# A change to a kernel

A Trainium2 kernel in raw Bass. Each change is traced through the code before it is run; then its result is given, and at the end why.

## The inputs

From the reference program:

~~~python
D_MODEL = 1024
BATCH = 1
SEQ = 512
DEPTH = 1
MEM_LEN = 256
N_HEADS_MLA = 8
QK_NOPE_DIM = 64
QK_ROPE_DIM = 32
QK_HEAD_DIM = QK_NOPE_DIM + QK_ROPE_DIM
V_HEAD_DIM = 64
Q_LORA_RANK = 3 * D_MODEL // 8
KV_LORA_RANK = D_MODEL // 4
MLA_WIDTH = N_HEADS_MLA * V_HEAD_DIM
CONV_WIDTH = D_MODEL // 2
CONV_K = 3
N_HEADS_MEM = 4
MEM_HEAD_DIM = 128
MEM_WIDTH = N_HEADS_MEM * MEM_HEAD_DIM
N_BRANCH = 3
ROPE_BASE = 10000.0
Q_BLOCK = 128
EPS = 1e-6
IN_SIZES = (Q_LORA_RANK, KV_LORA_RANK, QK_ROPE_DIM,
            CONV_WIDTH, CONV_WIDTH, CONV_WIDTH,
            MEM_WIDTH,
            MLA_WIDTH, CONV_WIDTH, MEM_WIDTH,
            N_BRANCH * D_MODEL)
IN_WIDTH = sum(IN_SIZES)
HEAD_DIM = 64
N_FOX_HEADS = 8
N_DIL_HEADS = 8
FOX_WIDTH = N_FOX_HEADS * HEAD_DIM
DIL_WIDTH = N_DIL_HEADS * HEAD_DIM
MIX_WIDTH = FOX_WIDTH + DIL_WIDTH
IN_WIDTH_2 = 3 * FOX_WIDTH + N_FOX_HEADS + 3 * DIL_WIDTH
DILATION_PATTERNS = ((128, 1), (512, 4), (2048, 16))
RMS_EPS = 1e-6
def setup_inputs(seed=0):
    out = dict(first_inputs(seed))
    for name, value in second_inputs(seed + 1).items():
        if name != "x":
            out[name + "_2"] = value
    return out
def setup_inputs(seed=0):
    import zlib
    import numpy as np
    out = dict(_drawn_inputs(seed))
    spreads = {}
    factors = {'q_norm_g': 5.464,
     'kv_norm_g': 4.503,
     'q_head_g': 5.471,
     'k_head_g': 5.435,
     'mem_norm_g': 4.305,
     'mem_q_g': 5.167,
     'mem_k_g': 5.284,
     'conv_b': 3.089,
     'norm1_g_2': 4.041,
     'b_forget_2': 50.408,
     'norm2_g_2': 2.898}
    for name, (base, spread) in spreads.items():
        noise = np.random.default_rng([zlib.crc32(name.encode()), seed]).standard_normal(out[name].shape)
        drawn = base * np.exp(spread * noise) if base else spread * noise
        out[name] = __import__('jax').numpy.asarray(drawn.astype(out[name].dtype))
    for name, factor in factors.items():
        out[name] = (out[name] * factor).astype(out[name].dtype)
    return out
~~~

## The kernel

This version passes the check below. Parts that the changes do not touch are left out, as marked.

~~~python
from contextlib import ExitStack
import numpy as np
import concourse.bass as bass
from concourse import mybir
F32 = mybir.dt.float32
F32R = mybir.dt.float32r
BF16 = mybir.dt.bfloat16
U32 = mybir.dt.uint32
I32 = mybir.dt.int32
ALU = mybir.AluOpType
ACT = mybir.ActivationFunctionType
AX = mybir.AxisListType
P = 128
D = 1024
KD = D // P
T = 512
TB = T // P
MEM = 256
MB = MEM // P
HEADS = 8
QL, KVL = 3, 2
NOPE, ROPE = 64, 32
QKD = NOPE + ROPE
HALF = ROPE // 2
DH = 64
# ... lines 26 to 28 left out
TOPK = 16
NT = 128
# ... lines 31 to 36 stand in the diff
PEER_HEADS = 8
NKEYS = 128
NEG = -1e30
BIG = 3.0e38
# ... lines 41 to 47 left out
CN = {}
# ... lines 49 to 55 left out
LOADS = []
PROJ = []
STEPS = []
TEMPS = {}
POST_OF = []
def build_schedule():
# ... lines 62 to 104 left out
    L = load("uv", 0, KVL * 512)
    for tb in range(TB):
# ... lines 107 to 110 left out
        key = {"qm": "mq", "mk": "mk"}[pairs[n][0]] + str(pairs[n][1]) if n >= 0 else None
# ... lines 112 to 119 left out
        for tb in range(MB):
# ... lines 121 to 137 left out
        for qb in range(TB):
# ... lines 139 to 190 left out
        for kb in range(MB):
            columns(a, kb)
        for kb in range(MB):
# ... lines 194 to 199 left out
    for f in range(KD):
        for b in range(3):
            n1 = tile("r", 3 * f + b, KD, P, True)
            n2 = tile("br", 3 * f + b, 4, P, True)
            post("rb", 3 * f + b, [n1, n2])
# ... lines 205 to 210 stand in the diff
    for g in range(2):
        Ls = [load("v2", 4 * g + c, 1024) for c in range(4)]
        for tb in range(TB):
# ... lines 214 to 222 left out
    for j in range(ATT2):
# ... lines 224 to 240 left out
        STEPS.append(("O", a))
        if j >= 13:
# ... lines 243 to 248 stand in the diff
        tile("wq", i, KD, P)
        if i:
            STEPS.append(("keys", i - 1))
    STEPS.append(("keys", 2 * PEER_HEADS - 1))
SPLIT = ("lat", "kpe", "conv", "gate", "qm", "r", "br", "wo", "qk2", "wo2", "wq")
PHASES = (("x", KD), ("b", 12), ("y", KD), ("x2", KD), ("o", KD), ("h2", KD))
def norm_shape(key):
    if key in ("x", "x2", "h2"):
        return KD, D, T
    if key == "mem":
        return KD, D, MEM
    if key == "ql":
        return QL, QL * P, T
    if key == "kvl":
        return KVL, KVL * P, T
    if key.startswith("mq"):
        return 1, P, T
    if key.startswith("mk"):
        return 1, P, MEM
    return 1, QKD, T
def program(nc, t_in, out):
    build_schedule()
    ctx = ExitStack()
    with ctx:
        def sem(name):
            return ctx.enter_context(nc.semaphore(name))
        LOW = 2 * KD * T + NKEEP + NCOLS + NCOLS % 2 + 640 + 24 + 3 * T + 2 + 2 * T
        HH = LOW + 16384
# ... lines 277 to 282 left out
        blocks = place("blocks", LOW, [SB - LOW], F32)
        TAIL = LOW + 16384 + 4096
        staged = place("staged", LOW, [16384], F32)
        tail = place("tail", TAIL, [SB - TAIL], F32)
        def region(off, n, k=None, of=None):
            at, base = of or ((low, 0) if off < LOW else (blocks, LOW))
            v = at[:, off - base:off - base + n]
            return v if k is None else v.rearrange("p (k n) -> p k n", k=k)
# ... lines 291 to 302 left out
        nmx, rsum, rinv = region(o, 8), region(o + 8, 8), region(o + 16, 8)
        o += 24
        lists_off = o
# ... lines 306 to 311 stand in the diff
        o += 3 * T + 2
        spare_off = o
        o += 2 * T
        assert o == LOW
        NW = 5
# ... lines 317 to 321 left out
        NQ = 3
        sq = region(o, NQ * T, NQ)
# ... lines 324 to 333 left out
        Pb = [region(o, T), region(spare_off, T), region(spare_off + T, T), region(lists_off + T, T)]
# ... lines 335 to 344 left out
        oT = region(o, 12 * T, 12)
# ... lines 346 to 363 left out
        def rt(off, n, k=None):
            return region(TAIL + off, n, k, (tail, TAIL))
        UR = rt(0, 4 * 1024, 4)
        AF = rt(8192, 4 * T, 4)
# ... lines 368 to 386 stand in the diff
        VR = UR
        picked = rt(19856, P)
        rated = rt(19984, P)
        token = rt(20112, 4)
# ... lines 391 to 397 left out
        VA = region(HH + 4096, TB * T).rearrange("p (t h d) -> p t h d", t=TB, h=HEADS)
        VB = region(R1, TB * T).rearrange("p (t h d) -> p t h d", t=TB, h=HEADS)
        mv = region(mv_off, MB * T, MB)
        PT = region(PT_off, 4 * T, 4)
# ... lines 402 to 409 left out
        ident = const[:, CN["ident"]:CN["ident"] + P]
        ones = const[:, CN["ones"]:CN["ones"] + P]
        rot = const[:, CN["rot"]:CN["rot"] + P]
        iota = const[:, CN["iota"]:CN["iota"] + P]
        iota16 = const[:, CN["iota16"]:CN["iota16"] + 16]
        def col(name, i=0, p0=0, p1=P):
            return cols[p0:p1, COLS[name] + i:COLS[name] + i + 1]
        bank = [ctx.enter_context(nc.psum_tensor(f"bank{i}", [P, T], F32)) for i in range(8)]
# ... lines 418 to 423 stand in the diff
        gates = nc.dram_tensor("gates", (NKEYS, P, TD), F32, kind="Internal").ap()
        s_x = [sem(f"x_tiles_{c}_loaded") for c in range(4)]
# ... lines 426 to 433 left out
        s_init2 = sem("second_block_buffers_set")
# ... lines 435 to 438 left out
        s_sq = sem("squares_ready")
        s_squsd = sem("squares_used")
        s_aux = sem("aux_bank_written")
        s_auxfree = [sem("aux_bank0_read"), sem("aux_bank1_read")]
        s_whi = sem("weight_high_parts")
        s_wlo = sem("weight_low_parts")
# ... lines 445 to 451 left out
        s_max = sem("row_maxima_done")
        s_E = sem("exponentials_done")
        s_W = sem("probabilities_normalised")
        s_X = sem("probabilities_transposed")
        s_Ph = sem("probability_high_parts")
        s_ct = sem("counts_transposed")
        s_PV = sem("value_products_done")
        s_O = sem("head_outputs_done")
# ... lines 460 to 466 left out
        s_qs = sem("key_scores_done")
        s_qe = sem("key_scores_copied")
        s_half = sem("halves_sorted")
        s_tk = sem("topk_blocks_done")
# ... lines 471 to 474 left out
        s_ix = sem("gather_lists_ready")
# ... lines 476 to 479 left out
        s_sm = sem("rank_differences_ready")
        s_ex = sem("rank_exponentials_done")
# ... lines 482 to 507 left out
        sq0, n = {}, 0
# ... lines 509 to 512 left out
        auxi, n = {}, 0
        for s in STEPS:
            if s[0] == "norm":
                auxi[("norm", s[1])] = n
                n += 1
            elif s[0] == "rope":
# ... lines 519 to 525 stand in the diff
        pv_no = {s[1:]: i + 1 for i, s in enumerate(x for x in STEPS if x[0] == "PV")}
        rope_no = {s[1:]: i + 1 for i, s in enumerate(x for x in STEPS if x[0] == "rope")}
        O_no = {s[1]: i + 1 for i, s in enumerate(x for x in STEPS if x[0] == "O")}
        post_no = {s[1:3]: s[4] for s in STEPS if s[0] == "post"}
        last_use = {}
        for n, (_, _, loads) in enumerate(PROJ):
# ... lines 532 to 535 left out
        for n, (kind, _, loads) in enumerate(PROJ):
# ... lines 537 to 545 left out
        UNITS = sorted(place_after, key=lambda n: (place_after[n], n))
# ... lines 547 to 673 left out
        def _(pool):
# ... lines 675 to 723 left out
            def element_gathers(g):
                if g:
                    pool.wait_ge(s_el, 64 * g)
                for k in range(4 * g, 4 * g + 4):
                    nc.gpsimd.indirect_dma_start(picked[:, k:k + 1], None, hidden_elements,
# ... lines 729 to 737 stand in the diff
                                                 bass.IndirectOffsetOnAxis(ap=expert_no[tb][:, k:k + 1], axis=0),
                                                 expert_gate[tb][:, k:k + 1], None, compute_op=ALU.add)\
# ... lines 740 to 752 stand in the diff
            for u in range(4):
                pool.wait_ge(s_kept[u], 32 * NS // 4)
# ... lines 755 to 761 left out
        def _(pe):
            mm = nc.tensor.matmul
            def need_aux(i):
                if i >= 2:
                    pe.wait_ge(s_auxfree[i % 2], i // 2)
            def proj(n):
# ... lines 768 to 802 left out
                def tok(lhs, nk, chunk):
                    for k in range(nk):
                        L = loads[k // chunk]
# ... lines 806 to 810 left out
                if kind in SPLIT:
                    last = split(QKD if kind == "kpe" else P, 4 if kind == "br" else KD)
                elif kind == "uq":
                    pe.wait_ge(s_norm, norm_no["ql"])
                    last = run(QL, QKD, lambda k: lat[:, k, :])
                elif kind == "uk":
                    pe.wait_ge(s_norm, norm_no["kvl"])
                    last = run(KVL, NOPE, lambda k: lat[:, QL + k, :])
                elif kind == "uv":
                    pe.wait_ge(s_norm, norm_no["kvl"])
                    last = tok(lambda k: lat[:, QL + k, i * P:(i + 1) * P], KVL, KVL)
                elif kind == "mk":
                    pe.wait_ge(s_norm, norm_no["mem"])
                    last = run(KD, P, lambda k: memT[:, k, :], N=MEM)
                elif kind == "mv":
                    pe.wait_ge(s_norm, norm_no["mem"])
                    last = tok(lambda k: memT[:, k, i * P:(i + 1) * P], KD, 2)
                elif kind == "wf":
                    last = run(KD, 8, normalised)
                elif kind == "v2":
# ... lines 831 to 849 stand in the diff
                pe.wait_ge(s_norm, norm_no[f"{'qk'[which]}{h}"])
                src = (qm1, km1)[which]
                mm(ax[i % 2][0:QKD, :], rot[0:QKD, 0:QKD], src[0:QKD, h % 2, :], start=True, stop=True)\
                    .then_inc(s_aux, 1)
            def operands(a):
                if a < HEADS:
                    return qm1[:, a % 2, :], km1[:, a % 2, :], QKD
                if a < 12:
# ... lines 858 to 871 stand in the diff
                    if a < HEADS:
                        pe.wait_ge(s_rope, rope_no[(a, 1)])
                    elif a < 12:
                        pe.wait_ge(s_norm, norm_no[f"mk{a - HEADS}"])
# ... lines 876 to 882 left out
                N = (qb + 1) * P if a >= 12 else n_keys(a) * P
                last = mm(ps[:, 0:N], q[0:K, qb * P:(qb + 1) * P], k[0:K, 0:N], start=True, stop=(a < 12))
                if 12 <= a < 20:
                    last = mm(ps[:, qb * P:N], idb, msf, start=False, stop=True)
                elif a >= 20:
                    last = mm(ps[:, 0:N], idb, msd[:, T - N:T], start=False, stop=True)
                last.then_inc(s_S, 1)
            def X(a, kb):
# ... lines 891 to 893 left out
                for qb in range(q0(a, kb) // P, TB):
                    last = nc.tensor.transpose(ps[:, qb * P:(qb + 1) * P], Pb[qb][:, kb * P:(kb + 1) * P], ident)
                last.then_inc(s_X, 1)
            def PV(a, kb):
                pe.wait_ge(s_Ph, x_no[(a, kb)])
                if kb == 0 and a > 0:
                    pe.wait_ge(s_O, O_no[a] - 1)
                if kb == 0 and a in (0, HEADS, 12, 20):
                    last_v = {0: ("uv", TB - 1), HEADS: ("mv", MB - 1), 12: ("v2", TB - 1), 20: ("v2", 2 * TB - 1)}[a]
                    pe.wait_ge(s_evac, pi[last_v] + 1)
                c0, nk, slot = q0(a, kb), n_keys(a), (x_no[(a, kb)] - 1) % 4
# ... lines 905 to 913 stand in the diff
                for m in range(4):
                    last = nc.tensor.transpose(ob[:, (3 - m) * P:(4 - m) * P], craw[:, c + m * P:c + (m + 1) * P],
                                               ident)
                last.then_inc(s_ct, 1)
            pe.wait_ge(s_const, 16)
            for s in STEPS:
                if s[0] == "proj":
# ... lines 921 to 926 stand in the diff
                    S(s[1], s[2])
# ... lines 928 to 933 left out
                elif s[0] == "keys":
# ... lines 935 to 938 left out
                    if i >= 4:
                        pe.wait_ge(s_qe, i - 3)
                    for tb in range(TB):
                        last = mm(bank[3 + i % 4][:, tb * P:(tb + 1) * P], pq[:, i % 4, tb * P:(tb + 1) * P],
# ... lines 943 to 977 left out
            for q in range(4):
# ... lines 979 to 986 stand in the diff
                act.wait_ge(s_rc, chain[0])
            def cast():
              act.wait_ge(s_raw, 16)
              act.wait_ge(s_const, 16)
              for dst, name, n in ((msf, "msf", 128), (msd, "msd", 512)):
                c = CN[name] - NKEEP
                nc.scalar.copy(dst, craw[:, c:c + n]).then_inc(s_cast, 1)
              act.wait_ge(s_ct, 1)
              nc.scalar.copy(cnt, ob[:, :]).then_inc(s_cast, 1)
              nc.scalar.copy(idb, ident).then_inc(s_cast, 1)
            def evac(n):
                kind, i, _ = PROJ[n]
# ... lines 999 to 1040 left out
                elif kind == "qk2":
# ... lines 1042 to 1046 left out
                    for u in range(2):
                        ins = A(dst[0:DH, (2 * p + u) % 4, :], ps[u * DH:(u + 1) * DH, :], ACT.Copy, scale=scale)
                    ins.then_inc(s_evac, 1)
                else:
# ... lines 1051 to 1053 left out
                    nc.scalar.copy(pq[:, i % 4, :], ps[:, :]).then_inc(s_evac, 1)
            def high_weights(u):
                kind, _, loads = PROJ[UNITS[u]]
                n = unit_size(u)
                L = loads[0]
# ... lines 1059 to 1061 left out
                nc.scalar.copy(flat(u, 0)[:, 0:n], ring[:, L % NW, 0:n]).then_inc(s_whi, 1)
            def square_summed(j):
                key = max((k for k in sq0 if sq0[k] <= j), key=lambda k: sq0[k])
                if j == sq0[key] + norm_shape(key)[0] - 1:
# ... lines 1066 to 1075 stand in the diff
                        src = xT[:, k, :]
                    elif key == "x2":
                        act.wait_ge(s_post, post_no[("res", k)])
                        src = xT[:, k, :]
                    elif key == "h2":
                        act.wait_ge(s_post, post_no[("res2", k)])
                        src = xT[:, k, :]
                    elif key == "ql":
                        act.wait_ge(s_evac, pi[("lat", k)] + 1)
                        src = lat[:, k, :]
                    elif key == "kvl":
                        act.wait_ge(s_evac, pi[("lat", QL + k)] + 1)
                        src = lat[:, QL + k, :]
                    elif key == "mem":
                        act.wait_ge(s_mem, 16)
                        src = memT[:, k, :]
                    elif key.startswith("mq"):
                        act.wait_ge(s_evac, pi[("qm", int(key[2:]))] + 1)
                        src = mq[:, int(key[2:]), :]
                    elif key.startswith("mk"):
                        act.wait_ge(s_evac, pi[("mk", int(key[2:]))] + 1)
                        src = mkT[:, int(key[2:]), :]
                    else:
                        h = int(key[1:])
                        act.wait_ge(s_evac, pi[("u" + key[0], h)] + 1)
                        src = (qm1 if key[0] == "q" else km1)[0:QKD, h % 2, :]
                    if j >= NQ:
                        square_summed(j - NQ)
                    A(sq[0:rows, j % NQ, 0:N], src, ACT.Square, scale=width ** -0.5).then_inc(s_sq, 1)
# ... lines 1105 to 1111 stand in the diff
                if j > 1:
                    act.wait_ge(s_norm, j - 1)
                r = rs[0:rows, 0:N]
                if key == "x":
                    act.wait_ge(s_par, 16)
                A(r, ax[i % 2][0:rows, 0:N], ACT.Ln, bias=col("eps", 0, 0, rows)).then_inc(s_auxfree[i % 2], 1)
                act.wait_ge(s_auxfree[i % 2], i // 2 + 1)
                A(r, r, ACT.Exp, scale=-0.5).then_inc(s_rs, 1)
            def rope_tables():
                act.wait_ge(s_cos, 1)
                A(sinT[NOPE:QKD, :], rtmp[NOPE:QKD, :], ACT.Sin).then_inc(s_tab, 1)
# ... lines 1123 to 1146 stand in the diff
                A(zsm[0:8, 1, :], zsm[0:8, 1, :], ACT.Ln, bias=1.0).then_inc(s_fch, 1)
            for s in STEPS:
                if s[0] == "proj":
                    evac(s[1])
                    for u in split_after.get(s[1], []):
# ... lines 1152 to 1157 stand in the diff
                    rope_tables()
                elif s[0] == "cast":
# ... lines 1160 to 1166 left out
                elif s[0] == "split":
                    for k in range(s[2], s[3]):
# ... lines 1169 to 1177 left out
                        else:
                            act.wait_ge(s_O, O_no[12 + 2 * k + 1])
                            act.wait_ge(s_proj, pi[("qk2", ATT2 - 1)] + 1)
                        nc.scalar.copy(hh[:, k, :], (yT if s[1] == "y" else oT)[:, k, :]).then_inc(s_hh, 1)
                elif s[0] == "high_h":
                    if s[1] == "x":
                        high_weights(0)
                    for k in range(KD):
# ... lines 1186 to 1189 left out
                        nc.scalar.copy(hh[:, k, :], hT[:, k, :]).then_inc(s_hh, 1)
                    if s[1] == "x":
                        high_weights(1)
# ... lines 1193 to 1201 stand in the diff
                nc.scalar.copy(U2[:, slot % 2, 0].rearrange("p k e -> p (k e)"), UR[:, slot, :]).then_inc(s_uhi, 1)
            def kept_tile(e, slot):
                act.wait_ge(s_hid, e + 1)
                at_least(act, s_kept[slot], (e - slot) * 8)
                A(AF[:, slot, :], bank[slot % 2][:, :], ACT.Gelu).then_inc(s_gelu, 1)
                high_u(e + 2, (slot + 2) % 4)
            def on_chip_tile(e):
                act.wait_ge(s_hid, e + 1)
                A(on_chip[:, e - NS, :], bank[e % 2][:, :], ACT.Gelu).then_inc(s_gelu, 1)
                if e + 2 < NT:
                    high_u(e + 2, (e + 2) % 4)
            high_u(0, 0)
            high_u(1, 1)
# ... lines 1215 to 1228 stand in the diff
                act.wait_ge(s_v[slot], it * 16 + 16)
                at_least(act, s_eo, j - 3)
                nc.scalar.copy(V2[slot // 2][:, slot % 2, 0], VR[:, slot, :]).then_inc(s_vhi, 1)
# ... lines 1232 to 1238 stand in the diff
                    high_v(e + 3 - NT, 0, e + 3 - NT)
                    high_a(e + 3 - NT, e + 3 - NT)
# ... lines 1241 to 1261 left out
        def _(dve):
            V = nc.vector
            chain = [0]
            def link(ins):
                chain[0] += 1
                ins.then_inc(s_d, 1)
                dve.wait_ge(s_d, chain[0])
            ended = {}
            def end(ins, s, name):
                ended[name] = (s, ended.pop(name, (s, 0))[1] + 1)
                ins.then_inc(s, 1)
# ... lines 1273 to 1351 left out
            def rope(h, which):
# ... lines 1353 to 1356 left out
                dve.wait_ge(s_aux, i + 1)
                V.tensor_tensor(rtmp[R, :], ax[i % 2][R, :], sinT[R, :], ALU.mult).then_inc(s_auxfree[i % 2], 1)
# ... lines 1359 to 1369 stand in the diff
                c = 4 * (a % 2) + qb
                p, total, inverse = Pb[qb][:, 0:N], rsum[:, c:c + 1], rinv[:, c:c + 1]
# ... lines 1372 to 1374 left out
                V.tensor_scalar(p, p, inverse, None, ALU.mult).then_inc(s_W, 1)
            def O(a):
                if HEADS <= a < 12:
                    dve.wait_ge(s_PV, pv_no[(a, n_keys(a) - 1)])
                    end(V.tensor_copy(oT[:, a, :], ob[:, :]), s_O, "s_O")
                    return
# ... lines 1381 to 1387 stand in the diff
                e = [ebuf[:, TEMPS[n] % NE, :] for n in ns]
                if kind == "conv":
# ... lines 1390 to 1418 left out
                else:
# ... lines 1420 to 1423 left out
                    V.scalar_tensor_tensor(z1, z, 0.0, z0, ALU.min, ALU.subtract).then_inc(s_fmag, 1)
                    dve.wait_ge(s_fch, 1)
                    link(V.scalar_tensor_tensor(z0, z, 0.0, z1, ALU.min, ALU.subtract))
# ... lines 1427 to 1452 stand in the diff
                elif s[0] == "split":
                    for k in range(s[2], s[3]):
# ... lines 1455 to 1469 left out
                    normalise(s[1], s[2])
                elif s[0] == "O":
# ... lines 1472 to 1515 stand in the diff
                    else:
# ... lines 1517 to 1560 stand in the diff
                dve.wait_ge(s_g[slot], it * 16 + 16)
                V.tensor_tensor(AF[:, slot, 0:TD], hid, GR[:, slot, :], ALU.mult).then_inc(s_act, 1)
                dve.wait_ge(s_vhi, j + 1)
                V.tensor_tensor(V2[slot // 2][:, slot % 2, 1], VR[:, slot, :], V2[slot // 2][:, slot % 2, 0].bitcast(F32),
                                ALU.subtract).then_inc(s_vlo, 1)
# ... lines 1566 to 1568 left out
            def rate(g):
                dve.wait_ge(s_el, g * 64 + 64)
                V.tensor_tensor(rated[:, bass.ds(g * 4, 4)], picked[:, bass.ds(g * 4, 4)],
                                row_gate[:, bass.ds(g * 4, 4)], ALU.mult).then_inc(s_rt, 1)
# ... lines 1573 to 1612 left out
def _tiles(np_, w, cols_per_tile):
    K, F = w.shape
    t = w.reshape(K // 128, 128, F // cols_per_tile, cols_per_tile).transpose(2, 1, 0, 3)
    return np_.ascontiguousarray(t).reshape(F // cols_per_tile, 128, -1)
def _rows(np_, w, per):
    K, F = w.shape
# ... lines 1619 to 1634 left out
    iota = np_.broadcast_to(np_.arange(128, dtype=f), (128, 128))
    iota16 = iota[:, :16]
# ... lines 1637 to 1654 left out
    part = {k: w[:, at[i]:at[i + 1]] for i, k in enumerate(
        ("ql", "kvl", "kpe", "cb", "cc", "cu", "qm", "ga", "gc", "gm", "r"))}
# ... lines 1657 to 1670 left out
    table = _np.concatenate([
        col("norm_g"), col("q_norm_g"), col("kv_norm_g"), pad(a["q_head_g"][0]), pad(a["k_head_g"][0]),
        a["conv_w"][0].reshape(12, 128).T, col("conv_b"), col("mem_norm_g"), col("mem_q_g"), col("mem_k_g"),
        a["b_gate"][0].reshape(3, 8, 128).transpose(1, 0, 2).reshape(24, 128).T, col("norm1_g_2"),
        col("norm2_g_2"), pad(a["b_forget_2"][0]),
        pad(_np.concatenate([_np.zeros(64, _np.float32), invf, invf])),
        _np.full((128, 1), EPS, _np.float32)], axis=1)
# ... lines 1678 to 1706 left out
~~~

## The check

Each version is built for the chip and then run in the instruction-level simulator with its race detector on. The run must end, and the outputs must be finite and agree with the reference within bounds. A version can fail by a data race, a semaphore race, a deadlock, NaN or inf, wrong values, a read of memory that it has not written, or a refusal by the build. The simulator fills memory that was never written with NaN and refuses most reads of bytes that still belong to an earlier tile.

## Change 1, to the kernel above

~~~diff
--- before.py
+++ after.py
@@ -31,6 +31,8 @@
 DENSE = 3
 TD = DENSE * P
 LOWS = 8
+EARLY = 3
+EXP_AT = [2] * EARLY + [2 + LOWS * (i + 1) for i in range(8 - EARLY)]
 NS = 96
 NL = NT - NS
 ROUNDS = NT // 4
@@ -205,6 +207,9 @@
     STEPS.append(("split", "y", 0, KD))
     for f in range(KD):
         post("res", f, [tile("wo", f, KD, P, True)])
+        STEPS.append(("square", "x2", f))
+        if f:
+            STEPS.append(("sum", "x2", f - 1))
     STEPS.append(("norm", "x2"))
     post("forget", 0, [tile("wf", 0, KD, 8, True)])
     STEPS.append(("high_h", "x2"))
@@ -243,6 +248,9 @@
             STEPS.append(("split", "o", *((0, 3), (3, 6), (6, KD))[j - 13]))
     for f in range(KD):
         post("res2", f, [tile("wo2", f, KD, P, True)])
+        STEPS.append(("square", "h2", f))
+        if f:
+            STEPS.append(("sum", "h2", f - 1))
     STEPS.append(("norm", "h2"))
     STEPS.append(("high_h", "h2"))
     for i in range(2 * PEER_HEADS):
@@ -306,6 +314,7 @@
         lists = region(o, 3 * T, 3)
         expert_no = [region(o + 2 * P * tb, P).bitcast(U32) for tb in range(TB)]
         expert_gate = [region(o + 2 * P * tb + P, P) for tb in range(TB)]
+        expert_lists = region(o, 2 * P * TB, TB)
         row_no = expert_no[DENSE]
         row_gate = expert_gate[DENSE]
         hidden_no = region(o + 2 * P * TB, P).bitcast(U32)
@@ -368,19 +377,19 @@
         pq = AF
         GR = rt(10240, 4 * TD, 4)
         sk = rt(12288, 2048, 16)
-        cand = rt(12288, 2048)
-        sc = rt(14336, 4 * T, 4)
-        eq = rt(14336, 2048)
+        cand = rt(14336, 1024)
+        eq = rt(15360, 1024)
+        sc = staged[:, 0:2 * PEER_HEADS * T].rearrange("p (i t) -> p i t", i=2 * PEER_HEADS)
         tva = rt(16384, 1024, 4).rearrange("p t (h k) -> p t h k", h=16)
         tia = rt(17408, 1024, 4).rearrange("p t (h k) -> p t h k", h=16).bitcast(U32)
-        tif = rt(18432, 256)
-        cs = rt(18688, 128, 8)
-        ci = rt(18816, 128, 8).bitcast(U32)
-        ca = rt(18944, 128).bitcast(U32)
-        cbf = rt(19072, 256, 2)
-        sel = rt(19328, 384, 3)
-        ee = rt(19712, 128)
-        es = rt(19840, 16)
+        tif = rt(18432, 128)
+        cs = rt(18560, 64, 4)
+        ci = rt(18624, 64, 4).bitcast(U32)
+        ca = rt(18688, 64).bitcast(U32)
+        cbf = rt(18752, 128, 2)
+        sel = rt(18880, 128, 2)
+        ee = rt(19008, 512, 8)
+        es = rt(19520, 16)
         assert TAIL + 19856 <= SB
         zeros = region(HH + 6144, 4 * TD)
         on_chip = staged[:, :].rearrange("p (e t) -> p e t", e=NL)
@@ -418,6 +427,7 @@
         pj = [bank[0], bank[1]]
         ax = [bank[2], bank[7]]
         scb = [bank[3], bank[4], bank[5]]
+        scb2 = [bank[3], bank[4], bank[5], bank[2], bank[7]]
         ob = bank[6]
         kept = nc.dram_tensor("kept_hidden", (NS, P, TD), F32, kind="Internal").ap()
         last_hidden = nc.dram_tensor("hidden_of_last_block", (NT, P, P), F32, kind="Internal").ap()
@@ -519,7 +529,16 @@
                 auxi[("rope",) + s[1:]] = n
                 n += 1
         tiles = [s for s in STEPS if s[0] in ("S", "X")]
+        first2 = next(i for i, s in enumerate(tiles) if s[1] >= 12)
+        def ring_of(i):
+            if i < first2:
+                return i - 3, scb[i % 3]
+            r = i - first2
+            before = i - 5 if r >= 5 else first2 - 1 - (first2 - 1 - r) % 3 if r < 3 else -1
+            return before, scb2[r % 5]
         tile_no = {s: i for i, s in enumerate(tiles)}
+        tile_bank = {s: ring_of(i)[1] for i, s in enumerate(tiles)}
+        tile_before = {s: ring_of(i)[0] for i, s in enumerate(tiles)}
         s_no = {s[1:]: i + 1 for i, s in enumerate(x for x in tiles if x[0] == "S")}
         x_no = {s[1:]: i + 1 for i, s in enumerate(x for x in tiles if x[0] == "X")}
         w_no = {s[1:]: i + 1 for i, s in enumerate(x for x in STEPS if x[0] == "W")}
@@ -729,9 +748,9 @@
                                                  bass.IndirectOffsetOnAxis(ap=hidden_no[:, k:k + 1], axis=0))\
                         .then_inc(s_el, 16)
             def scatter_head(tb, h):
-                if h == 0:
-                    pool.wait_ge(s_tk, tb + 1)
-                else:
+                if tb == 0:
+                    pool.wait_ge(s_tk, h + 1)
+                if h:
                     pool.wait_ge(s_sc[tb], 16 * TOPK * h)
                 for k in range(TOPK * h, TOPK * (h + 1)):
                     nc.gpsimd.indirect_dma_start(gate_elements,
@@ -740,13 +759,12 @@
                         .then_inc(s_sc[tb], 16)
             gate_elements = gates.rearrange("e p (t o) -> (e p t) o", o=1)
             pool.wait_ge(s_zero, 16 * NKEYS // 4)
-            for i in range(PEER_HEADS + 2 * (DENSE - 1)):
+            for h in range(PEER_HEADS):
                 for tb in range(DENSE):
-                    if 0 <= i - 2 * tb < PEER_HEADS:
-                        scatter_head(tb, i - 2 * tb)
+                    scatter_head(tb, h)
             v_rows = t_in["v"].rearrange("a b d -> (a b) d")
             hidden_elements = last_hidden.rearrange("e p (t o) -> (e p t) o", o=1)
-            pool.wait_ge(s_tk, TB)
+            pool.wait_ge(s_tk, PEER_HEADS)
             pool.wait_ge(s_hid, NT)
             for k in range(4):
                 row_gather(k)
@@ -831,19 +849,19 @@
                     tb = i % TB
                     last = tok(lambda k: hT[:, k, tb * P:(tb + 1) * P], KD, 2)
                 last.then_inc(s_proj, 1)
+            def sum_squares(key, k):
+                nk, width, N = norm_shape(key)
+                i, j = auxi[("norm", key)], sq0[key] + k
+                if k == 0:
+                    need_aux(i)
+                rows = min(width, P)
+                pe.wait_ge(s_sq, j + 1)
+                mm(ax[i % 2][0:rows, 0:N], ones[0:rows, 0:rows], sq[0:rows, j % NQ, 0:N],
+                   start=(k == 0), stop=(k == nk - 1)).then_inc(s_squsd if k < nk - 1 else s_aux, 1)
             def norm(key):
-                nk, width, N = norm_shape(key)
-                i = auxi[("norm", key)]
-                need_aux(i)
-                rows = min(width, P)
-                for k in range(nk):
-                    j = sq0[key] + k
-                    pe.wait_ge(s_sq, j + 1)
-                    last = mm(ax[i % 2][0:rows, 0:N], ones[0:rows, 0:rows], sq[0:rows, j % NQ, 0:N],
-                              start=(k == 0), stop=(k == nk - 1))
-                    if k < nk - 1:
-                        last.then_inc(s_squsd, 1)
-                last.then_inc(s_aux, 1)
+                nk = norm_shape(key)[0]
+                for k in range(nk - 1 if key in ("x2", "h2") else 0, nk):
+                    sum_squares(key, k)
             def rope(h, which):
                 i = auxi[("rope", h, which)]
                 need_aux(i)
@@ -858,14 +876,13 @@
                     return mq[:, a - HEADS, :], mkT[:, a - HEADS, :], P
                 return Q2[:, (a - 12) % 4, :], K2[:, (a - 12) % 4, :], NOPE + 1
             def score_bank(step):
-                n = tile_no[step]
-                if n >= 3:
-                    was = tiles[n - 3]
+                if tile_before[step] >= 0:
+                    was = tiles[tile_before[step]]
                     if was[0] == "S":
                         pe.wait_ge(s_E, s_no[was[1:]])
                     else:
                         pe.wait_ge(s_Ph, x_no[was[1:]])
-                return scb[n % 3]
+                return tile_bank[step]
             def S(a, qb):
                 q, k, K = operands(a)
                 if qb == 0:
@@ -905,9 +922,9 @@
                 if HEADS <= a < 12:
                     v = mv[:, kb, (a - HEADS) * P:(a - HEADS + 1) * P]
                 else:
-                    v = (VA if a < 20 else VB)[:, kb, a if a < HEADS else (a - 12) % 8, :]
-                rows = P if HEADS <= a < 12 else DH
-                mm(ob[0:rows, c0:T], v, PT[:, slot, c0:T], start=(kb == 0), stop=(kb == nk - 1)).then_inc(s_PV, 1)
+                    pair = (a if a < HEADS else (a - 12) % 8) // 2 * 2
+                    v = (VA if a < 20 else VB)[:, kb, pair:pair + 2, :].rearrange("p h d -> p (h d)")
+                mm(ob[:, c0:T], v, PT[:, slot, c0:T], start=(kb == 0), stop=(kb == nk - 1)).then_inc(s_PV, 1)
             def counts():
                 pe.wait_ge(s_raw, 16)
                 c = CN["cnt"] - NKEEP
@@ -921,6 +938,8 @@
                     proj(s[1])
                 elif s[0] == "norm":
                     norm(s[1])
+                elif s[0] == "sum":
+                    sum_squares(s[1], s[2])
                 elif s[0] == "rope":
                     rope(s[1], s[2])
                 elif s[0] == "S":
@@ -979,8 +998,16 @@
                 outputs(NT - 4 + q, q, last=q == 3)
         @block.scalar
         def _(act):
-            A = nc.scalar.activation
             chain = [0]
+            table = [None]
+            def A(out, in_, function, **parameters):
+                if function in (ACT.Ln, ACT.Exp):
+                    if table[0] != "ln_exp":
+                        nc.scalar.preload_act_table_set("natural_log_exp_and_others")
+                        table[0] = "ln_exp"
+                elif function not in (ACT.Square, ACT.Identity, ACT.Copy):
+                    table[0] = function
+                return nc.scalar.activation(out, in_, function, **parameters)
             def link(ins):
                 chain[0] += 1
                 ins.then_inc(s_rc, 1)
@@ -1066,10 +1093,10 @@
                     act.wait_ge(s_aux, auxi[("norm", key)] + 1)
                 else:
                     act.wait_ge(s_squsd, j + 1 - sum(1 for k in sq0 if sq0[k] + norm_shape(k)[0] - 1 <= j))
-            def squares(key):
+            def squares(key, parts=None):
                 nk, width, N = norm_shape(key)
                 rows = min(width, P)
-                for k in range(nk):
+                for k in parts or range(nk):
                     j = sq0[key] + k
                     if key == "x":
                         act.wait_ge(s_x[k // 2], 16)
@@ -1105,7 +1132,7 @@
             def norm(key):
                 nk, width, N = norm_shape(key)
                 rows = min(width, P)
-                if ("sq", key) not in STEPS:
+                if ("sq", key) not in STEPS and key not in ("x2", "h2"):
                     squares(key)
                 i, j = auxi[("norm", key)], norm_no[key]
                 act.wait_ge(s_aux, i + 1)
@@ -1123,24 +1150,24 @@
                 act.wait_ge(s_cos, 2)
                 A(cosT[NOPE:QKD, :], cosT[NOPE:QKD, :], ACT.Sin).then_inc(s_tab, 1)
             def E(a, qb):
-                n = tile_no[("S", a, qb)]
+                scores = tile_bank[("S", a, qb)]
                 act.wait_ge(s_max, s_no[(a, qb)])
                 if a > 0:
                     done = n_keys(a - 1) - 1
                     act.wait_ge(s_X, x_no[(a - 1, min(qb, done) if a > 12 else done)])
                 N, c = (qb + 1) * P if a >= 12 else n_keys(a) * P, 4 * (a % 2) + qb
                 if a < 20:
-                    A(Pb[qb][:, 0:N], scb[n % 3][:, 0:N], ACT.Exp, bias=nmx[:, c:c + 1],
+                    A(Pb[qb][:, 0:N], scores[:, 0:N], ACT.Exp, bias=nmx[:, c:c + 1],
                       accum_out=rsum[:, c:c + 1]).then_inc(s_E, 1)
                 else:
-                    A(Pb[qb][:, 0:N], scb[n % 3][:, 0:N], ACT.Exp, bias=nmx[:, c:c + 1]).then_inc(s_E, 1)
+                    A(Pb[qb][:, 0:N], scores[:, 0:N], ACT.Exp, bias=nmx[:, c:c + 1]).then_inc(s_E, 1)
             def high_probs(a, kb):
                 x = x_no[(a, kb)]
                 act.wait_ge(s_X, x)
                 if x > 4:
                     act.wait_ge(s_PV, x - 4)
                 c0 = q0(a, kb)
-                nc.scalar.copy(PT[:, (x - 1) % 4, c0:T], scb[tile_no[("X", a, kb)] % 3][:, c0:T]).then_inc(s_Ph, 1)
+                nc.scalar.copy(PT[:, (x - 1) % 4, c0:T], tile_bank[("X", a, kb)][:, c0:T]).then_inc(s_Ph, 1)
             def forget(n):
                 act.wait_ge(s_fmag, 1)
                 link(A(zsm[0:8, 1, :], zsm[0:8, 1, :], ACT.Exp))
@@ -1152,6 +1179,8 @@
                         high_weights(u)
                 elif s[0] == "sq":
                     squares(s[1])
+                elif s[0] == "square":
+                    squares(s[1], [s[2]])
                 elif s[0] == "norm":
                     norm(s[1])
                 elif s[0] == "rope_tables":
@@ -1193,9 +1222,7 @@
                 elif s[0] == "keys":
                     i = s[1]
                     act.wait_ge(s_qs, i + 1)
-                    if i >= 4:
-                        act.wait_ge(s_half, i - 3)
-                    nc.scalar.copy(sc[:, i % 4, :], bank[3 + i % 4][:, :]).then_inc(s_qe, 1)
+                    nc.scalar.copy(sc[:, i, :], bank[3 + i % 4][:, :]).then_inc(s_qe, 1)
             def high_u(e, slot):
                 act.wait_ge(s_u[slot], (e - slot) * 4 + 16)
                 at_least(act, s_hid, e - 1)
@@ -1215,14 +1242,14 @@
             act.wait_ge(s_hx, 1)
             for b in range(8):
                 nc.scalar.copy(xT[:, b, :], bank[b][:, :]).then_inc(s_hxc, 1)
-            def with_exponentials(e):
-                if e % LOWS == LOWS - 1:
-                    act.wait_ge(s_sm, e // LOWS + 1)
-                    A(ee, ee, ACT.Exp).then_inc(s_ex, 1)
+            with_exps = max(EXP_AT) // 4 * 4 + 4
+            for e in range(with_exps):
+                for h in range(PEER_HEADS):
+                    if EXP_AT[h] == e:
+                        act.wait_ge(s_sm, h + 1)
+                        A(ee[:, h, :], ee[:, h, :], ACT.Exp).then_inc(s_ex, 1)
                 kept_tile(e, e % 4)
-            for e in range(TB * LOWS):
-                with_exponentials(e)
-            with act.Fori(TB * LOWS // 4, NS // 4) as it:
+            with act.Fori(with_exps // 4, NS // 4) as it:
                 for u in range(4):
                     kept_tile(it * 4 + u, u)
             def high_v(j, it, slot):
@@ -1232,7 +1259,7 @@
             def high_a(j, slot):
                 act.wait_ge(s_act, j + 1)
                 nc.scalar.copy(A2[:, slot, 0], AF[:, slot, 0:TD]).then_inc(s_ahi, 1)
-            act.wait_ge(s_tk, TB)
+            act.wait_ge(s_tk, PEER_HEADS)
             for e in range(NS, NT):
                 on_chip_tile(e)
                 if e >= NT - 3:
@@ -1359,11 +1386,10 @@
                 link(V.tensor_tensor(x, x, cosT[R, :], ALU.mult))
                 end(V.tensor_tensor(x, x, rtmp[R, :], ALU.add), s_rope, "s_rope")
             def S(a, qb):
-                n = tile_no[("S", a, qb)]
                 dve.wait_ge(s_S, s_no[(a, qb)])
                 N = (qb + 1) * P if a >= 12 else n_keys(a) * P
                 c = 4 * (a % 2) + qb
-                V.tensor_reduce(nmx[:, c:c + 1], scb[n % 3][:, 0:N], AX.X, ALU.max, negate=True).then_inc(s_max, 1)
+                V.tensor_reduce(nmx[:, c:c + 1], tile_bank[("S", a, qb)][:, 0:N], AX.X, ALU.max, negate=True).then_inc(s_max, 1)
             def normalise(a, qb):
                 dve.wait_ge(s_E, s_no[(a, qb)])
                 N = (qb + 1) * P if a >= 12 else n_keys(a) * P
@@ -1381,7 +1407,7 @@
                 dve.wait_ge(s_PV, pv_no[(a, n_keys(a) - 1)])
                 h = a if a < HEADS else a - 12
                 r0 = DH * (h % 2)
-                end(V.tensor_copy(oT[r0:r0 + DH, h // 2, :], ob[0:DH, :]), s_O, "s_O")
+                end(V.tensor_copy(oT[r0:r0 + DH, h // 2, :], ob[r0:r0 + DH, :]), s_O, "s_O")
             def post(kind, i, ns):
                 for n in ns:
                     dve.wait_ge(s_evac, n + 1)
@@ -1427,26 +1453,8 @@
                     link(V.tensor_scalar(z0, z0, -1.0, None, ALU.mult))
                     link(V.memset(z1, 1.0))
                     end(V.tensor_tensor_scan(z2, z1, z0, 0.0, ALU.mult, ALU.add), s_post, "s_post")
-            def sorted_half(i):
-                dve.wait_ge(s_qe, i + 1)
-                b = sc[:, i % 4, :].rearrange("p (t k) -> p t k", t=TB)
-                for tb in range(TB):
-                    ins = V.max(tva[:, tb, i, 0:8], b[:, tb, :])
-                link(ins)
-                for tb in range(TB):
-                    ins = V.max_index(tia[:, tb, i, 0:8], tva[:, tb, i, 0:8], b[:, tb, :])
-                link(ins)
-                for tb in range(TB):
-                    ins = V.match_replace(b[:, tb, :], tva[:, tb, i, 0:8], b[:, tb, :], -BIG)
-                link(ins)
-                for tb in range(TB):
-                    ins = V.max(tva[:, tb, i, 8:16], b[:, tb, :])
-                link(ins)
-                for tb in range(TB):
-                    ins = V.max_index(tia[:, tb, i, 8:16], tva[:, tb, i, 8:16], b[:, tb, :])
-                end(ins, s_half, "s_half")
             for s in STEPS:
-                if s[0] in ("norm", "rope", "O", "post", "keys"):
+                if s[0] in ("norm", "rope", "O", "post"):
                     settle()
                 if s[0] == "norm":
                     norm(s[1])
@@ -1472,44 +1480,62 @@
                     O(s[1])
                 elif s[0] == "post":
                     post(s[1], s[2], s[3])
-                elif s[0] == "keys":
-                    sorted_half(s[1])
             def low_u(e, slot):
                 dve.wait_ge(s_uhi, e + 1)
                 V.tensor_tensor(U2[:, slot % 2, 1].rearrange("p k e -> p (k e)"), UR[:, slot, :],
                                 U2[:, slot % 2, 0].rearrange("p k e -> p (k e)").bitcast(F32),
                                 ALU.subtract).then_inc(s_ulo, 1)
-            def retrieve(tb):
-                tv, ti = tva[:, tb], tia[:, tb]
-                tvh = tv.rearrange("p (h w) k -> p h w k", w=2)
-                c4 = cand.rearrange("p (h a b) -> p h a b", h=8, a=16)
-                ch = cand.rearrange("p (h n) -> p h n", h=8)
-                link(V.tensor_tensor(c4, tvh[:, :, 0, :].unsqueeze(3).to_broadcast([P, 8, 16, 16]),
-                                     tvh[:, :, 1, :].unsqueeze(2).to_broadcast([P, 8, 16, 16]), ALU.add))
-                link(V.tensor_copy(tif, ti.rearrange("p h k -> p (h k)")))
-                for h in range(8):
-                    ins = V.max(cs[:, h, 0:8], ch[:, h, :])
+            def sorted_half(i):
+                dve.wait_ge(s_qe, i + 1)
+                b = sc[:, i, :].rearrange("p (t k) -> p t k", t=TB)
+                for tb in range(TB):
+                    ins = V.max(tva[:, tb, i, 0:8], b[:, tb, :])
+                link(ins)
+                for tb in range(TB):
+                    ins = V.max_index(tia[:, tb, i, 0:8], tva[:, tb, i, 0:8], b[:, tb, :])
+                link(ins)
+                for tb in range(TB):
+                    ins = V.match_replace(b[:, tb, :], tva[:, tb, i, 0:8], b[:, tb, :], -BIG)
                 link(ins)
                 yield
-                for h in range(8):
-                    ins = V.max_index(ci[:, h, 0:8], cs[:, h, 0:8], ch[:, h, :])
+                for tb in range(TB):
+                    ins = V.max(tva[:, tb, i, 8:16], b[:, tb, :])
+                link(ins)
+                for tb in range(TB):
+                    ins = V.max_index(tia[:, tb, i, 8:16], tva[:, tb, i, 8:16], b[:, tb, :])
+                link(ins)
+            def retrieve(h):
+                for w in range(2):
+                    yield from sorted_half(2 * h + w)
+                    yield
+                c4 = cand.rearrange("p (t a b) -> p t a b", t=TB, a=16)
+                ch = cand.rearrange("p (t n) -> p t n", t=TB)
+                shape = [P, TB, 16, 16]
+                link(V.tensor_tensor(c4, tva[:, :, 2 * h, :].unsqueeze(3).to_broadcast(shape),
+                                     tva[:, :, 2 * h + 1, :].unsqueeze(2).to_broadcast(shape), ALU.add))
+                numbers = tif.rearrange("p (t w m) -> p t w m", t=TB, w=2)
+                link(V.tensor_copy(numbers, tia[:, :, 2 * h:2 * h + 2, :]))
+                for tb in range(TB):
+                    ins = V.max(cs[:, tb, 0:8], ch[:, tb, :])
                 link(ins)
                 yield
-                for h in range(8):
-                    ins = V.match_replace(ch[:, h, :], cs[:, h, 0:8], ch[:, h, :], -BIG)
+                for tb in range(TB):
+                    ins = V.max_index(ci[:, tb, 0:8], cs[:, tb, 0:8], ch[:, tb, :])
+                link(ins)
+                for tb in range(TB):
+                    ins = V.match_replace(ch[:, tb, :], cs[:, tb, 0:8], ch[:, tb, :], -BIG)
                 link(ins)
                 yield
-                for h in range(8):
-                    ins = V.max(cs[:, h, 8:16], ch[:, h, :])
+                for tb in range(TB):
+                    ins = V.max(cs[:, tb, 8:16], ch[:, tb, :])
                 link(ins)
-                e3 = ee.rearrange("p (h k) -> p h k", h=8)
-                V.tensor_tensor(e3, cs, cs[:, :, 0:1].to_broadcast([P, 8, 16]), ALU.subtract).then_inc(s_sm, 1)
-                yield
-                for h in range(8):
-                    ins = V.max_index(ci[:, h, 8:16], cs[:, h, 8:16], ch[:, h, :])
+                V.tensor_tensor(ee[:, h, :].rearrange("p (t k) -> p t k", t=TB), cs,
+                                cs[:, :, 0:1].to_broadcast([P, TB, 16]), ALU.subtract).then_inc(s_sm, 1)
+                for tb in range(TB):
+                    ins = V.max_index(ci[:, tb, 8:16], cs[:, tb, 8:16], ch[:, tb, :])
                 link(ins)
                 yield
-                cif = ci.rearrange("p h k -> p (h k)")
+                cif = ci.rearrange("p t k -> p (t k)")
                 for w in range(2):
                     if w == 0:
                         link(V.tensor_scalar(ca, cif, 4, None, ALU.logical_shift_right))
@@ -1517,44 +1543,58 @@
                         link(V.tensor_scalar(ca, cif, 15, None, ALU.bitwise_and))
                     link(V.tensor_copy(cbf[:, w, :], ca))
                     q3 = eq.rearrange("p (r m) -> p r m", m=16)
-                    q4 = eq.rearrange("p (h k m) -> p h k m", h=8, k=16)
-                    tf = tif.rearrange("p (h w m) -> p h w m", h=8, w=2)[:, :, w, :]
-                    link(V.tensor_tensor(q3, cbf[:, w, :].unsqueeze(2).to_broadcast([P, P, 16]),
-                                         iota16.unsqueeze(1).to_broadcast([P, P, 16]), ALU.is_equal))
-                    link(V.tensor_tensor(q4, q4, tf.unsqueeze(2).to_broadcast([P, 8, 16, 16]), ALU.mult))
+                    q4 = eq.rearrange("p (t k m) -> p t k m", t=TB, k=16)
+                    link(V.tensor_tensor(q3, cbf[:, w, :].unsqueeze(2).to_broadcast([P, 64, 16]),
+                                         iota16.unsqueeze(1).to_broadcast([P, 64, 16]), ALU.is_equal))
+                    link(V.tensor_tensor(q4, q4, numbers[:, :, w, :].unsqueeze(2).to_broadcast(shape), ALU.mult))
+                    link(V.tensor_reduce(sel[:, w, :], q3, AX.X, ALU.add))
                     if w == 0:
                         yield
-                    link(V.tensor_reduce(sel[:, w, :], q3, AX.X, ALU.add))
-                    yield
-                number = cbf[:, 0, :]
+                number, place = cbf[:, 0, :], cbf[:, 1, :]
+                ks = slice(TOPK * h, TOPK * (h + 1))
                 link(V.scalar_tensor_tensor(number, sel[:, 0, :], float(NKEYS), sel[:, 1, :], ALU.mult, ALU.add))
-                if tb < DENSE:
-                    link(V.tensor_scalar(cbf[:, 1, :], number, float(TD), token[:, tb:tb + 1], ALU.mult, ALU.add))
-                    V.tensor_copy(expert_no[tb], cbf[:, 1, :]).then_inc(s_ix, 1)
-                else:
-                    V.tensor_copy(row_no, number).then_inc(s_ix, 1)
-                    link(V.tensor_scalar(cbf[:, 1, :], number, float(P), token[:, 0:1], ALU.mult, ALU.add))
-                    V.tensor_copy(hidden_no, cbf[:, 1, :]).then_inc(s_ix, 1)
-                dve.wait_ge(s_ix, tb + 1 if tb < DENSE else TB + 1)
-                dve.wait_ge(s_ex, tb + 1)
-                link(V.tensor_reduce(es[:, 0:8], e3, AX.X, ALU.add))
-                link(V.reciprocal(es[:, 8:16], es[:, 0:8]))
-                V.tensor_tensor(expert_gate[tb].rearrange("p (h k) -> p h k", h=8), e3,
-                                es[:, 8:16].unsqueeze(2).to_broadcast([P, 8, 16]), ALU.mult).then_inc(s_tk, 1)
+                for tb in range(TB):
+                    part = slice(TOPK * tb, TOPK * (tb + 1))
+                    ins = V.tensor_scalar(place[:, part], number[:, part], float(TD if tb < DENSE else P),
+                                          token[:, tb % DENSE:tb % DENSE + 1], ALU.mult, ALU.add)
+                link(ins)
+                link(V.tensor_copy(expert_lists[:, 0:DENSE, ks].bitcast(U32),
+                                   place[:, 0:TOPK * DENSE].rearrange("p (t k) -> p t k", t=DENSE)))
+                link(V.tensor_copy(row_no[:, ks], number[:, TOPK * DENSE:]))
+                link(V.tensor_copy(hidden_no[:, ks], place[:, TOPK * DENSE:]))
+            def set_gates(h):
+                dve.wait_ge(s_ex, h + 1)
+                e3 = ee[:, h, :].rearrange("p (t k) -> p t k", t=TB)
+                link(V.tensor_reduce(es[:, 0:4], e3, AX.X, ALU.add))
+                link(V.reciprocal(es[:, 4:8], es[:, 0:4]))
+                V.tensor_tensor(expert_lists[:, :, P + TOPK * h:P + TOPK * (h + 1)], e3,
+                                es[:, 4:8].unsqueeze(2).to_broadcast([P, TB, 16]), ALU.mult).then_inc(s_tk, 1)
             dve.wait_ge(s_kb[3], 16 * 4)
-            link(V.tensor_tensor(cbf[:, 0, :], ident, iota, ALU.mult))
-            link(V.tensor_reduce(token[:, 0:1], cbf[:, 0, :], AX.X, ALU.add))
+            link(V.tensor_tensor(eq[:, 0:P], ident, iota, ALU.mult))
+            link(V.tensor_reduce(token[:, 0:1], eq[:, 0:P], AX.X, ALU.add))
             for tb in range(1, DENSE):
                 ins = V.tensor_scalar(token[:, tb:tb + 1], token[:, 0:1], float(P * tb), None, ALU.add)
             link(ins)
-            low_u(0, 0)
-            low_u(1, 1)
-            for tb in range(TB):
-                for i, _ in enumerate(retrieve(tb)):
-                    low_u(LOWS * tb + i + 2, (LOWS * tb + i + 2) % 4)
-            low_u(TB * LOWS + 2, 2)
-            low_u(TB * LOWS + 3, 3)
-            with dve.Fori(TB * LOWS // 4 + 1, NT // 4) as it:
+            for h in range(EARLY):
+                for _ in retrieve(h):
+                    pass
+            lows = 0
+            for h in range(EARLY, PEER_HEADS):
+                low_u(lows, lows % 4)
+                low_u(lows + 1, (lows + 1) % 4)
+                lows += 2
+                for i, _ in enumerate(retrieve(h)):
+                    if i < LOWS - 2:
+                        low_u(lows, lows % 4)
+                        lows += 1
+                    if i == 3:
+                        for before in range(EARLY) if h == EARLY else [h - 1]:
+                            set_gates(before)
+            for u in range(4):
+                low_u(lows + u, (lows + u) % 4)
+            set_gates(PEER_HEADS - 1)
+            assert lows % 4 == 0
+            with dve.Fori(lows // 4 + 1, NT // 4) as it:
                 for u in range(4):
                     low_u(it * 4 + u, u)
             def gated(j, it, slot, hid):
~~~

### Trace

1. Hunks in order.
 - `EARLY`, `EXP_AT`: constants.
 - `square`/`sum` steps for x2 and h2: `sq`, `ax`, `s_sq`, `s_squsd`.
 - `expert_lists`: a view of `lists`.
 - Tail layout: `cand`, `eq`, `tif` … `es`; `sc` moves to `staged`.
 - `scb2`, `ring_of`: score banks 3, 4, 5, 2, 7.
 - Pool scatter order: `s_tk` now counts heads.
 - PE: `sum_squares`, `score_bank`, PV with 128 output rows.
 - ACT: `A` wrapper with a table preload, `squares(parts)`, `E`, `high_probs`, `keys` without `s_half`, exponentials per head.
 - DVE: `S`, `O`, sorting moved out of the steps, `retrieve(h)`, `set_gates`.

2. Constants and loop counts. `EXP_AT` is [2,2,2,10,18,26,34,42], so `with_exps` is 42//4*4+4 = 44 and the Fori runs 11 to 24. `retrieve` yields once in each `sorted_half` and once after it (4), after the first `max`, after `match_replace`, after the second `max_index`, and once at w=0: 8 in all. Each head from 3 gives 2 lows plus 6 (`i < LOWS - 2`), so `lows` ends at 40. Four more make 44, and the DVE Fori starts at 40//4+1 = 11. The counts meet.

3. Can the exponentials deadlock against `low_u`?
 - First: lows 0 and 1 are issued after the three early retrievals. ACT at e=2 has passed hid 2 and waits `s_sm` 1..3, already posted. DVE reaches `set_gates(0..2)` after low 5, which needs `high_u(5)`, issued in `kept_tile(3)`, after those exponentials.
 - Middle: head 3 posts `s_sm` 4 after lows 0..7. ACT at e=10 needs hid 10, hence lows 8 and 9, at the start of head 4. `set_gates(3)` follows low 13; `high_u(13)` is in `kept_tile(11)`, after the exponential.
 - Last: lows 40..43 precede `set_gates(7)`. Low 43 needs `kept_tile(41)`; ACT then reaches e=42, with `s_sm` 8 posted in head 7. No cycle exists.

4. Tail addresses: `cand` 14336–15360, `eq` –16384, `tva` –17408, `tia` –18432, `tif` –18560, `cs` –18624, `ci` –18688, `ca` –18752, `cbf` –18880, `sel` –19008, `ee` –19520, `es` –19536, below `picked` at 19856. None of these overlap one another. `cand` no longer lies on `sk` (12288–14336), which PE may still read for later keys while early heads are retrieved.

5. `sc` takes words 0..8191 of `staged`, 16 slots of 512, each written once, so the removed `s_half` wait protected a reuse that is gone. Later overwriting by `on_chip` starts after `act.wait_ge(s_tk, PEER_HEADS)`, which follows all sorting. Earlier contents: does anything needed during the query projections lie there? `assert o == LOW` is followed by `NW = 5`, and the lines placing the weight ring and split units are left out. If the ring began at LOW, loads for later wq tiles would race with `sc`. The printed lines do not fix that address, so this remains open.

6. Score banks. For r < 3, `first2 - 1 - (first2 - 1 - r) % 3` is the last older tile congruent to r modulo 3, hence the same bank. For r = 3 and 4 there is no wait: is bank 2 or 7 still being read? Second-block scores need qk2 evacuated, which needs the normalised x2, which comes after the `Ln` read of `ax`. Older aux uses precede that through the same chain. For r >= 5 the wait is on tile i-5.
 On return to norms, `need_aux` does not count score tiles. PE has by then waited on `s_Ph` for the final transposes, before the PV products that feed wo2; the E reads precede those through `s_W`. Closed. The Trainium skill's page on PSUM makes collisions a matter of bank and quadrant, and these waits cover whole banks.

7. Does the deeper ring lose protection for `nmx` and `rsum`? Column 4*(a%2)+qb recurs at a+2. DVE normalises head a, having waited `s_E`, before that reduction in its own stream. ACT's E still waits for `s_X` of the preceding head. Both remain ordered.

8. PV. `VA[:, kb, pair:pair + 2, :]` is 2*64 contiguous columns, so output is 128 rows of bank 6. Head h's rows are r0 = 64*(h%2), and `O` copies `ob[r0:r0 + DH, :]` to the same partitions of `oT`. The neighbour head's V is written: `last_v` is the last token block, and each block covers all eight heads. The other half is finite and unused.

9. Interleaved squares. ACT square f waits the post of f, which needs evac f, already in ACT's stream. Square f needs sum f-3, issued by PE after projection f-2. Sums 0..6 run at f=1..7; `range(nk - 1, nk)` adds k=7 and increments `s_aux`. The first has start at k=0, the last stop at k=7, and the projections between are not printed with an `ax` output. `[s[2]]` is non-empty even for f=0. The numbering lines of `sq0` are left out, but no other key's squares fall between.

10. Lists. `region(o, 2*P*TB, TB)` is [P,4,256]: numbers in 0:128, gates in 128:256, matching `expert_no` and `expert_gate`. Index writes are linked before `set_gates` posts `s_tk`. Pool waits `h + 1` at tb 0, before all three blocks of head h; the heads use disjoint columns. The largest index, about 16384*384 = 6.3 million, is below 2^24, the exactness limit given by the Trainium skill's VectorE page. For tb=3, `token[:, 0]` with factor P reproduces the old `hidden_no`.

11. DVE reuse. `cs` is read by the unlinked subtraction, but the `max_index` after it is linked before `cs` is rewritten. Three consecutive `set_gates` share `es`: the unlinked product reads 4:8, the next reduction writes 0:4 and is linked before the reciprocal writes 4:8. `ee[:, h]` is read only after `s_ex` h+1. Neither `s_half` nor `s_ix` gets increments now; no printed wait uses either, though the left-out queues cannot be checked.

12. The table wrapper tracks Gelu, so each change back to Exp or Ln loads the set. The Trainium skill's ScalarE page says `natural_log_exp_and_others` holds both. Accumulator and bias arguments are keywords and pass through.

13. Weighing: control flow, banks, lists and layout close. The riskiest access is `sc` in `staged` while wq weights stream; its later side closes with `act.wait_ge(s_tk, PEER_HEADS)`, while its earlier side rests on left-out placements. A data race there is the first alternative, then a leftover wait. No printed line establishes a fault, so a pass is forecast.

Verdict before the run: it passes the check (chance of passing: 66 in 100).

### Result

The version failed with a data race.

~~~text
RaceCondition: Single-core race (core 0)
WRITE(staged) without proper synchronization with prior op READ(blocks) which is Pool instruction #141, but this WRITE is only synchronized with Pool instructions through #140.
Prior Instruction I-1268 :  PL TensorTensor wait:S[second_block_buffers_set]>=1 out=[dt.float32r@u_split_set+1024:[[4096, 128], [1, 1024]]] in=[dt.float32@blocks_set:[[40960, 128], [1, 1024]], dt.float32@u_split_set:[[4096, 128], [1, 1024]]] op=AluOpType.subtract  update:S[weight_low_parts]++1
Current Instruction I-10623 : ACT TensorCopy wait:S[key_scores_done]>=1 out=[dt.float32@staged_set:[[16384, 128], [1, 512]]] in=[dt.float32@bank3_set:[[512, 128], [1, 512]]]  update:S[key_scores_copied]++1
~~~

## Why change 1 failed

Another version passed the same check. Against the failing version:

~~~diff
--- before.py
+++ after.py
@@ -379,7 +379,7 @@
         sk = rt(12288, 2048, 16)
         cand = rt(14336, 1024)
         eq = rt(15360, 1024)
-        sc = staged[:, 0:2 * PEER_HEADS * T].rearrange("p (i t) -> p i t", i=2 * PEER_HEADS)
+        sc = staged[:, 8192:8192 + 2 * PEER_HEADS * T].rearrange("p (i t) -> p i t", i=2 * PEER_HEADS)
         tva = rt(16384, 1024, 4).rearrange("p t (h k) -> p t h k", h=16)
         tia = rt(17408, 1024, 4).rearrange("p t (h k) -> p t h k", h=16).bitcast(U32)
         tif = rt(18432, 128)
~~~

The change moves `sc` to `staged[:, 0:2 * PEER_HEADS * T]`, words 0 to 8191 of `staged`. `staged` and `blocks` are both placed at `LOW`, so these are also words 0 to 8191 of `blocks`. Pool I-1268 reads words 0 to 1023 of `blocks`, and ACT I-10623 writes words 0 to 511. I-1268 increments `weight_low_parts`, so it is a weight split, likely reading ring slot 0 with a later `wq` tile.

The copy waits only for `key_scores_done` >= 1. That signal covers the splits PE had waited for by then, Pool instructions through #140. I-1268 is #141, so nothing orders the write after its read. The rule is the message's: a write must be ordered after the earlier read of the same bytes. In the kernel before the change, `sc = rt(14336, 4 * T, 4)` lay above `TAIL`, away from these words.

The repair's single `sc` line moves the 8192 words to 8192 to 16383, which is disjoint from words 0 to 1023. It cures the pair by address. A chip would be exposed too: the Trainium skill's architecture page calls unsynchronised access to the same memory a real hazard. If the copy landed first, Pool would subtract from scores instead of weights (not run).

The trace in hindsight. Step 5 reached the place and asked the right question, "If the ring began at LOW, loads for later wq tiles would race with `sc`", then left it open; step 13 turned that into a pass. Its "each written once" holds only for ACT's copies, since `V.match_replace(b[:, tb, :], ...)` rewrites each slot in place. That ACT fills each `sc` slot once does make the `s_half` wait needless, but it says nothing about the buffer that owned those bytes before.

The printed code pointed to an overlap. `assert o == LOW` is followed at once by `NW = 5`, the ring's slot count, and allocation goes on from there with `sq = region(o, NQ * T, NQ)`. `blocks` and `staged` share `LOW`. `tile("wq", i, KD, P)` precedes `("keys", i - 1)`, so when the first scores are copied, weights for later tiles are still to be split, and the keys copy waits only for `s_qs`.

Step 5 looked to loads of later tiles; the run met Pool's read of a tile already loaded. The later wait it cited, `act.wait_ge(s_tk, PEER_HEADS)`, protects `sc` from `on_chip`, not the ring from `sc`.

To carry over. When a buffer moves onto an alias of a region that is still in use, list the readers of the old contents on every engine and check that the new writer's wait covers the last of them. A signal from PE covers only the weight splits that PE has already waited for.
